# A change to a kernel

A Trainium2 kernel in raw Bass. Each change is traced through the code before it is run; then its result is given, and at the end why.

## The inputs

From the reference program:

~~~python
D_MODEL = 1024
BATCH = 1
SEQ = 256
DEPTH = 1
DEC_BATCH = 8
DEC_SEQ = 8
PAST_LEN = 2048
PAGE_SIZE = 128
RET_HEADS = 4
RET_DK = 128
RET_DV = 256
RET_QK = RET_HEADS * RET_DK
RET_V = RET_HEADS * RET_DV
ROPE_BASE = 10000.0
SSM_INNER = 2 * D_MODEL
SSM_HEADDIM = 64
SSM_HEADS = SSM_INNER // SSM_HEADDIM
SSM_GROUPS = 4
SSM_DSTATE = 128
CONV_WIDTH = 4
CONV_DIM = SSM_INNER + 2 * SSM_GROUPS * SSM_DSTATE
DT_MIN = 0.001
DT_MAX = 0.1
CHUNK = 128
N_EXPERTS = 32
TOP_K = 4
D_FF = D_MODEL
SWIGLU_LIMIT = 7.0
SWIGLU_ALPHA = 1.702
MOE_BLOCK = 128
EPS = 1e-6
IN_PROJ_DIM = 2 * RET_QK + 2 * RET_V + SSM_INNER + CONV_DIM + SSM_HEADS + 2 * D_MODEL
kernel_name = 'retnet_mamba2_gptoss_hybrid_step'
~~~

The reference program's inputs, by name, type and shape:

~~~text
x_prompt: float32 [1, 256, 1024]
x_sample: float32 [8, 8, 1024]
state_ret: float32 [1, 8, 4, 128, 256]
state_ssm: float32 [1, 8, 32, 64, 128]
state_conv: float32 [1, 8, 3, 3072]
norm_mix: float32 [1, 1024]
w_in: float32 [1, 1024, 10272]
ret_norm: float32 [1, 4, 256]
w_out_ret: float32 [1, 1024, 1024]
conv_w: float32 [1, 4, 3072]
conv_b: float32 [1, 3072]
dt_bias: float32 [1, 32]
a_log: float32 [1, 32]
d_skip: float32 [1, 32]
ssm_norm: float32 [1, 2048]
w_out_ssm: float32 [1, 2048, 1024]
w_out: float32 [1, 1024, 1024]
norm_ffn: float32 [1, 1024]
w_router: float32 [1, 1024, 32]
b_router: float32 [1, 32]
w_gate_up: float32 [1, 32, 1024, 2048]
b_gate_up: float32 [1, 32, 2048]
w_down: float32 [1, 32, 1024, 1024]
b_down: float32 [1, 32, 1024]
norm_final: float32 [1024]
~~~

## The kernel

This version passes the check below. Parts that the changes do not touch are left out, as marked.

~~~python
from contextlib import ExitStack, contextmanager
import math
import numpy as np
import concourse.bass as bass
from concourse import mybir
F32 = mybir.dt.float32
BF16 = mybir.dt.bfloat16
I32 = mybir.dt.int32
U32 = mybir.dt.uint32
ALU = mybir.AluOpType
ACT = mybir.ActivationFunctionType
AX = mybir.AxisListType
P = 128
D_MODEL = 1024
SEQ, DEC_BATCH, DEC_SEQ, PAST_LEN = 256, 8, 8, 2048
TOKENS = SEQ + DEC_BATCH * DEC_SEQ
TILES = 3
ROWS = (128, 128, 64)
# ... lines 19 to 21 left out
RET_HEADS, RET_DK, RET_DV = 4, 128, 256
# ... lines 23 to 28 left out
N_EXPERTS, TOP_K, D_FF = 32, 4, 1024
LIMIT, ALPHA = 7.0, 1.702
EPS = 1e-6
KT = D_MODEL // P
CH = 512
COL_Q, COL_V, COL_G, COL_Z = 0, 1024, 2048, 3072
COL_XBC = COL_Z + INNER
COL_DT = COL_XBC + CONV_DIM
# ... lines 37 to 44 stand in the diff
CHUNKS = 6
NOWHERE = float(1 << 20)
NEG = -1.0e30
# ... lines 48 to 50 left out
def constants():
# ... lines 52 to 57 left out
    scale = RET_DK ** -0.5
    def rows(a):
# ... lines 60 to 68 left out
    parts = {
# ... lines 70 to 83 left out
        "seq_cols": np.tile((np.arange(DEC_BATCH)[:, None] == np.arange(NS)[None] // DEC_SEQ).reshape(1, -1), (P, 1)),
        "cos": np.concatenate(list(np.cos(ang)), 1),
        "sin": np.concatenate(list(np.sin(ang)), 1),
        "k_decay": np.exp(lg[None] * (P - 1.0 - np.arange(P)[:, None])) * scale,
# ... lines 88 to 93 stand in the diff
                                np.where(np.arange(P)[None] // NS == np.arange(P)[:, None] // NS,
                                         SEQ + np.arange(P)[None] % NS, -1)], 1),
        "lanes": np.tile(np.arange(P)[None] % LANES, (P, 1)),
# ... lines 97 to 103 left out
    return np.ascontiguousarray(np.concatenate([np.asarray(a, f) for a in parts.values()], 1)), at, n
RET_GAMMA = [1.0 - 2.0 ** (-5.0 - h) for h in range(RET_HEADS)]
class Chain:
    def __init__(self, eng, sem):
        self.eng, self.sem, self.n, self.at = eng, sem, 0, 0
    def link(self, ins):
        ins.then_inc(self.sem, 1)
        self.n += 1
        self.eng.wait_ge(self.sem, self.at + self.n)
# ... lines 113 to 124 left out
def program(nc, x_all, cst, parc, rowp, norm_final, w_in, w_out_ret, w_out_ssm, w_out, w_router,
# ... lines 126 to 128 left out
    with ExitStack() as ctx:
        def sb(name, shape, dt=F32):
            return ctx.enter_context(nc.sbuf_tensor(name, shape, dt))
        def sem(name):
            return ctx.enter_context(nc.semaphore(name))
        CST = sb("CST", [P, CW])
        X = sb("X", [P, TILES, D_MODEL])
# ... lines 136 to 142 left out
        def const(name, width, r=P, start=0):
            return CST[0:r, C[name] + start:C[name] + start + width]
# ... lines 145 to 204 left out
        RMS = small(32)
# ... lines 206 to 221 left out
        squares, variance, deviation = sem("squares"), sem("variance"), sem("deviation")
# ... lines 223 to 263 left out
        def sync_mixer(sp):
            sp.dma_start(X[:, 0:2, :], x_all[0:SEQ, :].rearrange("(t p) d -> p t d", p=P)).then_inc(s_x, 16)
            sp.dma_start(X[0:NS, 2, :], x_all[SAMPLE, :]).then_inc(s_x, 16)
            sp.dma_start(CST[:, :], cst).then_inc(s_cst, 16)
            sp.dma_start(PARC[:, 0:736], parc).then_inc(s_par, 16)
            sp.dma_start(ROWP[:, :, :].rearrange("p a b -> p (a b)"), rowp.to_broadcast([P, 128])).then_inc(s_par, 16)
            sp.dma_start(WDT[:, :, :], w_cols(w_in, COL_DT, SSM_HEADS)).then_inc(s_wdt, 16)
            sp.dma_start(WR[:, :, :], w_cols(w_router, 0, N_EXPERTS)).then_inc(s_wdt, 16)
# ... lines 272 to 349 left out
        def tensor_mixer(pe):
# ... lines 351 to 499 left out
            def retain(t, banks, carried, open_end):
                r = ROWS[t]
                pe.wait_ge(score_ready, t + 1)
                for h in range(RET_HEADS):
                    out = banks[h // 2][0:r, RET_DV * (h % 2):RET_DV * (h % 2 + 1)]
                    v = QKV[0:r, t, 1024 + RET_DV * h:1024 + RET_DV * (h + 1)]
                    if open_end:
                        mm = pe.matmul(out, SM[0:r, h, 0:r], v, start=(h % 2 == 0), stop=False,
                                       skip_group_check=True)
# ... lines 509 to 536 left out
            for g in range(GROUPS):
                pe.matmul(PS[2 + g][0:NS, :], ZERO[:, 0:NS], ZERO[:, :], start=True, stop=False,
                          skip_group_check=True)
# ... lines 540 to 564 left out
            for n in range(6):
                mm = pe.matmul(PS[n][0:NS, :], ZERO[:, 0:NS], ZERO[:, :], start=False, stop=True,
                               skip_group_check=True)
# ... lines 568 to 622 left out
        def scalar_mixer(act, chain):
            summed = 0
            def square_sum(src, r, col, sink):
# ... lines 626 to 629 left out
                act.activation(sink, src, ACT.Square, accum_out=RMS[0:r, col:col + 1]).then_inc(squares, 1)
            act.sem_inc(raw_ready, 8)
            act.sem_inc(gate_evac, 8)
# ... lines 633 to 638 left out
            act.activation(RMS[:, 0:3], RMS[:, 0:3], ACT.Sqrt).then_inc(deviation, 1)
            with act.Fori(0, 3) as j:
                for s in range(2):
                    for m in range(4):
# ... lines 643 to 647 left out
                        act.activation(
                            raw[:, PROMPT_RAW + 1:RAW].rearrange("p (b i) -> p b i", b=DEC_BATCH)[:, :, TAPS - 1:],
                            PS[4 * s + m][:, SAMPLE].rearrange("p (b i) -> p b i", b=DEC_BATCH),
                            ACT.Copy).then_inc(raw_ready, 1)
                act.wait_ge(conv_done, j * 8 + 16)
                v = XBC[:, bass.ds(j * 8, 8), :]
                act.activation(v, v, ACT.Silu).then_inc(silu_xbc, 1)
            act.wait_ge(s_par, 32)
            act.activation(NA, a_log, ACT.Exp).then_inc(na_ready, 1)
            for place, (kind, i) in enumerate(BESIDE_QKV):
                if kind in ("x", "b", "qk"):
# ... lines 659 to 669 left out
                    act.activation(dst, src, ACT.Copy).then_inc(turn_evac, 1)
# ... lines 671 to 713 left out
            act.activation(RMS[:, 4:16], RMS[:, 4:16], ACT.Sqrt).then_inc(deviation, 1)
# ... lines 715 to 722 left out
            for t in range(TILES):
                r = ROWS[t]
                act.wait_ge(s_z_in, 16 * TILES)
                act.activation(Z[0:r, t, :], Z[0:r, t, :], ACT.Silu).then_inc(z_silu, 1)
# ... lines 727 to 732 left out
            act.activation(RMS[:, 16:28], RMS[:, 16:28], ACT.Sqrt).then_inc(deviation, 1)
            with act.Fori(0, 2) as j:
                for s in range(2):
                    for m in range(4):
                        act.wait_ge(gate_mm, j * 8 + (4 * s + m + 1))
                        act.activation(SG[:, bass.ds(j * 8 + (4 * s + m), 1), :].squeeze(1),
                                       PS[4 * s + m][:, 0:TOKENS], ACT.Sigmoid).then_inc(gate_evac, 1)
        def rms_of(dve, chain, lo, hi, width, nth, n_squares):
            v = RMS[:, lo:hi]
            dve.wait_ge(squares, n_squares)
            dve.tensor_scalar(v, v, 1.0 / width, EPS, ALU.mult, ALU.add).then_inc(variance, 1)
            dve.wait_ge(deviation, nth)
            chain.link(dve.reciprocal(v, v))
        def vector_mixer(dve, chain):
            dve.sem_inc(conv_done, 8)
            dve.sem_inc(upd_evac, 2)
            dve.sem_inc(sil_used, 2)
            dve.sem_inc(ob_evac, 4)
            dve.memset(RMS, 1.0).then_inc(rms_init, 1)
# ... lines 752 to 794 left out
            dve.tensor_scalar(CUM, ECUM, 1.0, None, ALU.add).then_inc(dt_w, 1)
# ... lines 796 to 806 left out
            def rotate(t):
# ... lines 808 to 817 left out
                dve.tensor_tensor(hi, parts[2], parts[3], ALU.add).then_inc(rotated, 1)
# ... lines 819 to 856 left out
            def weigh(u):
# ... lines 858 to 862 left out
                dve.tensor_tensor(v, v, cb.unsqueeze(1).to_broadcast([r, HPG, r]), ALU.mult).then_inc(wts_ready, 1)
            def spread(ap):
                return heads(ap, HPG, HEADDIM)
            def by_head(ap):
                return ap.rearrange("p (h n) -> p h n", h=HPG)
            def take(u):
# ... lines 869 to 872 left out
                if t == 2:
                    dve.tensor_tensor(XS[0:r, t, cols], XS[0:r, t, cols], PS[5][0:r, :], ALU.add).then_inc(y_evac, 1)
                    return
                chain.link(dve.tensor_tensor(XS[0:r, t, cols], XS[0:r, t, cols], PS[5][0:r, :], ALU.add))
                if t == 1:
# ... lines 878 to 882 left out
                    dve.tensor_tensor(SSM_PR[:, cols], SSM_PR[:, cols], PS[7][:, :], ALU.add).then_inc(y_evac, 1)
# ... lines 884 to 983 left out
            for n in range(8):
                dve.wait_ge(oa_mm, n + 1)
                dve.tensor_tensor(SG[:, n, :], SG[:, n, :], PS[n][:, 0:TOKENS], ALU.mult).then_inc(oa_evac, 1)
            dve.wait_ge(oa_evac, 8)
            with chain.fori(2, 4) as j:
                for s in range(2):
                    for m in range(2):
# ... lines 991 to 995 left out
                        dve.tensor_tensor(MERGED[:, bass.ds(j * 4 + i, 1), :].squeeze(1), a, b,
                                          ALU.add).then_inc(ob_evac, 1)
# ... lines 998 to 1005 left out
        def pool_mixer(pool, chain):
            pool.sem_inc(tails_done, 8)
# ... lines 1008 to 1073 left out
        CMP = region(32768, MAX_OVER * N_EXPERTS).rearrange("p (b e) -> p b e", e=N_EXPERTS)
        ROWS_OF = X[:, :, :].rearrange("p t n -> p (t n)")
        XG, ACTB, GLU, LIN = (ROWS_OF[:, 512 * n:512 * (n + 1)] for n in range(4))
        XTE, ACTT = (ROWS_OF[:, 512 * n:512 * (n + 1)].rearrange("p (q h n) -> p q h n", q=4, h=2) for n in (4, 5))
        YB, SILU = region(32768, 512), region(33280, 512)
        SPREAD = [region(33792 + 384 * s, 384) for s in range(2)]
# ... lines 1080 to 1083 left out
        def temp(n):
            nonlocal o
            o += n
            assert o <= 3072
            return TEMPS[:, o - n:o]
# ... lines 1089 to 1093 left out
        IDX8F = tiles(temp(24), 8)
# ... lines 1095 to 1099 left out
        MOVED = tiles(temp(96), 32)
        COUNT = temp(32)
        OVER_OF = temp(32)
        OVER_TO = temp(32)
        FIRST_OVER = temp(32)
        PICKED = temp(384).rearrange("p (t k e) -> p t k e", t=TILES, k=TOP_K)
        IN_COL = temp(12 * BLOCK_COLS).rearrange("p (t k n) -> p t k n", t=TILES, k=TOP_K)
        LANE_K = tiles(temp(12), 4)
# ... lines 1108 to 1117 stand in the diff
        TOKEN_F = temp(BLOCK_COLS)
        GATE_OF = temp(BLOCK_COLS)
        TOKEN = temp(BLOCK_COLS).bitcast(I32)
# ... lines 1121 to 1157 stand in the diff
            return w.rearrange("(h p q) n -> p h q n", h=2, q=4)[:, c // 2, 2 * (c % 2):2 * (c % 2) + 2, :]
        def down_rows(w, c):
            return w.rearrange("(h p q) n -> p h q n", h=2, q=4)[:, c, :, :]
        def up_slot(n):
            return RING[n % SLOTS].rearrange("p (q n) -> p q n", q=2)
# ... lines 1163 to 1210 stand in the diff
                sp.dma_start(y_out[TOK0[t]:TOK0[t] + r, :], OUT[0:r, t, :]).then_inc(s_y, 16)
            sp.wait_ge(s_y, 16 * TILES)
        def tensor_experts(pe):
# ... lines 1214 to 1255 left out
            def turn(src, bank, done):
                by_row = src.rearrange("p (c q) -> p q c", q=4)
                for q in range(4):
                    mm = pe.transpose(quads(bank)[:, q, :], by_row[:, q, :], ident)
                mm.then_inc(done, 1)
            def bias(bank, chosen, at):
# ... lines 1262 to 1268 stand in the diff
                        for h in range(2):
# ... lines 1270 to 1356 stand in the diff
                    at = 152 + 4 * h + n
                    act.dma_start(PARC[32 * n:32 * n + 32, 736 + 4 * h:740 + 4 * h],
# ... lines 1359 to 1361 left out
            for n in range(3):
                rows = slice(32 * n, 32 * n + 32)
                act.dma_start(BIAS_F32[rows, 0:2 * D_FF], b_gate_up).then_inc(s_bias, 16)
                act.dma_start(BIAS_F32[rows, 2 * D_FF:3 * D_FF], b_down).then_inc(s_bias, 16)
            for t in range(TILES):
                r = ROWS[t]
                act.wait_ge(x1_ready, 3 + t + 1)
                act.wait_ge(squares, 27 + t)
                act.activation(SQ[0:r, :], X[0:r, t, :], ACT.Square,
                               accum_out=RMS[0:r, 28 + t:29 + t]).then_inc(squares, 1)
            act.wait_ge(variance, 4)
# ... lines 1373 to 1411 stand in the diff
            for t in range(TILES):
                r = ROWS[t]
                dve.tensor_scalar(H2[0:r, t, :], X[0:r, t, :], RMS[0:r, 28 + t:29 + t], None,
                                  ALU.mult).then_inc(h2_ready, 1)
            for n in range(6):
                t, k0 = n // 2, 4 * (n % 2)
                r = ROWS[t]
                dve.wait_ge(turn3_mm, n + 1)
# ... lines 1420 to 1426 stand in the diff
            for t in range(TILES):
                r = ROWS[t]
# ... lines 1429 to 1447 left out
            dve.tensor_scalar(GATE[NS:P, 2, :], RMS[NS:P, 0:TOP_K], 0.0, None, ALU.mult).then_inc(gate_arg, 1)
# ... lines 1449 to 1458 left out
            for n in range(2, -(-TOKENS // LANES)):
                dve.scalar_tensor_tensor(RANK_DIV, RANK, float(LANES * n), RANK_DIV, ALU.is_ge, ALU.add)
                chain.link(dve.scalar_tensor_tensor(OVER_OF, COUNT, float(LANES * n), OVER_OF, ALU.is_gt, ALU.add))
# ... lines 1462 to 1479 stand in the diff
                ins = dve.tensor_tensor(IN_COL[:, t, :, :],
                                        const("blocks", BLOCK_COLS).unsqueeze(1).to_broadcast([P, TOP_K, BLOCK_COLS]),
                                        heads(BLOCK_K[:, t, :], TOP_K, BLOCK_COLS), ALU.is_equal)
            chain.link(ins)
            for t in range(TILES):
                dve.tensor_scalar(IN_BLOCK[:, t, :, 0, :], IN_COL[:, t, :, :], const("token", 1, P, t), None, ALU.mult)
                ins = dve.tensor_tensor(IN_BLOCK[:, t, :, 1, :], IN_COL[:, t, :, :],
                                        heads(GATE[:, t, :], TOP_K, BLOCK_COLS), ALU.mult)
            ins.then_inc(places_ready, 1)
# ... lines 1489 to 1548 stand in the diff
                                                   NF[0:r, CH * h:CH * (h + 1)], ALU.mult, ALU.mult)
                ins.then_inc(out_ready, 1)
        def pool_experts(pool, chain):
# ... lines 1552 to 1554 left out
            for n in range(1, 3):
# ... lines 1556 to 1559 left out
                for m in range(n, 3):
                    ins = pool.tensor_copy(BIAS[parts[m], :], BIAS_F32[parts[m], :])
# ... lines 1562 to 1587 stand in the diff
            sync_mixer(sp)
            sync_experts(sp)
# ... lines 1590 to 1667 left out
~~~

## The check

Each version is built for the chip and then run in the instruction-level simulator with its race detector on. The run must end, and the outputs must be finite and agree with the reference within bounds. A version can fail by a data race, a semaphore race, a deadlock, NaN or inf, wrong values, a read of memory that it has not written, or a refusal by the build. The simulator fills memory that was never written with NaN and refuses most reads of bytes that still belong to an earlier tile.

## Change 1, to the kernel above

~~~diff
--- before.py
+++ after.py
@@ -37,8 +37,8 @@
 COL_GATES = COL_DT + SSM_HEADS
 LANES = 64
 MAX_OVER = 20
-TAIL = 1 + MAX_OVER
-BLOCK_COLS = N_EXPERTS + MAX_OVER
+LOOP_COLS = 2 + MAX_OVER
+BLOCK_COLS = LOOP_COLS + N_EXPERTS - 1
 SLOTS = 8
 SLOT = 4096
 PHYS = (6, 7, 2, 3, 4, 5, 0, 1)
@@ -88,6 +88,8 @@
         "k_decay_s": rows(np.exp(lg[None] * (DEC_SEQ - 1.0 - loc[:, None])) * scale),
         "seq_rows": rows(np.arange(NS)[:, None] // DEC_SEQ == np.arange(DEC_BATCH)[None]),
         "experts": np.tile(np.arange(N_EXPERTS)[None], (P, 1)),
+        "first_col": np.tile(np.where(np.arange(N_EXPERTS) == 0, 0, LOOP_COLS - 1 + np.arange(N_EXPERTS))[None],
+                             (P, 1)),
         "blocks": np.tile(np.arange(BLOCK_COLS)[None], (P, 1)),
         "token": np.concatenate([(TOK0[t] + np.arange(P))[:, None] + 1 for t in range(TILES)], 1),
         "iota": np.concatenate([np.tile(np.arange(SEQ)[None], (P, 1)),
@@ -1108,10 +1110,11 @@
         BLOCK_K = tiles(temp(12), 4)
         GATE = tiles(temp(12), 4)
         GSUM = temp(3)
-        EXPERT_F = temp(TAIL)
-        EXPERT = temp(TAIL).bitcast(I32)
-        N_TAIL = temp(1).bitcast(I32)
-        SELECT = temp(TAIL // 2 + 1).bitcast(BF16)
+        EXPERT_F = temp(LOOP_COLS)
+        NO_MORE = temp(LOOP_COLS - 1)
+        NEXT = temp(LOOP_COLS - 1).bitcast(I32)
+        N_LOOP = temp(1).bitcast(I32)
+        SELECT = temp(LOOP_COLS // 2 + 1).bitcast(BF16)
         SELECT_OF = temp(N_EXPERTS // 2).bitcast(BF16)
         SELB = temp(LANES // 2).bitcast(BF16)
         EMPTY = temp(BLOCK_COLS)
@@ -1121,37 +1124,49 @@
         GATHER_AT = temp(1).bitcast(I32)
         h2_dram = nc.dram_tensor("normalized_rows", (TOKENS, D_MODEL), F32).ap()
         s_bias, s_nf, s_h2, s_rows = sem("biases_in"), sem("norm_final_in"), sem("h2_out"), sem("norm_rows_in")
+        s_first = [sem(f"slot_{n}_in_loop") for n in range(CHUNKS)]
         s_slot = [sem(f"slot_{n}_in") for n in range(SLOTS)]
-        gathered, s_y = sem("gathered"), sem("y_out_done")
+        s_last = sem("last_half_in")
+        s_y = sem("y_out_done")
         bias_ready, h2_ready, turn3_mm, h2t_ready, logits_mm = (
             sem("bias_ready"), sem("h2_ready"), sem("turn3_mm"), sem("h2t_ready"), sem("logits_mm"))
         taken_ready, rank_mm, acc_init, places_ready, lists_mm, lists_ready = (
             sem("taken_ready"), sem("rank_mm"), sem("acc_init"), sem("places_ready"), sem("lists_mm"),
             sem("lists_ready"))
         gate_arg, gate_exp = sem("gate_arg"), sem("gate_exp")
-        slot_used, spread_mm, act_turned, x_turned = (
-            sem("slot_used"), sem("spread_mm"), sem("act_turned"), sem("x_turned"))
-        x_ready, glu_ready, lin_ready, silu_ready, act_ready, actt_ready = (
-            sem("x_ready"), sem("glu_ready"), sem("lin_ready"), sem("silu_ready"), sem("act_ready"),
-            sem("actt_ready"))
-        y_ready, select_ready, spread_ready = sem("y_ready"), sem("select_ready"), sem("spread_ready")
-        end_squares, end_var, end_dev, out_ready = (
-            sem("end_squares"), sem("end_variance"), sem("end_deviation"), sem("out_ready"))
+        class Steps:
+            def __init__(self, part):
+                self.gathered, self.x_turned, self.x_ready = (
+                    sem(part + "gathered"), sem(part + "x_turned"), sem(part + "x_ready"))
+                self.slot_used, self.glu_ready, self.lin_ready, self.silu_ready = (
+                    sem(part + "slot_used"), sem(part + "glu_ready"), sem(part + "lin_ready"),
+                    sem(part + "silu_ready"))
+                self.act_ready, self.act_turned, self.actt_ready = (
+                    sem(part + "act_ready"), sem(part + "act_turned"), sem(part + "actt_ready"))
+                self.y_ready, self.spread_ready, self.spread_mm = (
+                    sem(part + "y_ready"), sem(part + "spread_ready"), sem(part + "spread_mm"))
+        loop, line = Steps("loop_"), Steps("line_")
+        select_ready = sem("select_ready")
+        end_mm, end_squares, end_var, end_dev, out_ready = (
+            sem("end_mm"), sem("end_squares"), sem("end_variance"), sem("end_deviation"), sem("out_ready"))
         xg_ready, index_set, index_seen = sem("xg_ready"), sem("index_set"), sem("index_seen")
         ACC = PS[0:5]
         G_BANK, L_BANK, Y_BANK = PS[5], PS[6], PS[7]
         LAST = N_EXPERTS - 1
-        LAST_CHUNK = CHUNKS * LAST
+        CHUNKS_ALL = CHUNKS * LAST
         def up_chunk(e):
-            return 0 if e == 0 else CHUNKS * e - 2
+            return {1: 0, 2: CHUNKS}.get(e, CHUNKS * e - 8)
         def down_chunk(e):
-            return CHUNKS * e + 8 if e < LAST - 1 else CHUNKS * e + 4
+            return {1: 4, LAST: CHUNKS_ALL - 2}.get(e, CHUNKS * e + 2)
         def up_done(e):
             return up_chunk(e) + 4
         def down_done(e):
             return down_chunk(e) + 2
         def landed(chunk):
-            return s_slot[chunk % SLOTS], 16 * (chunk // SLOTS + 1)
+            assert chunk >= CHUNKS
+            return s_slot[chunk % SLOTS], 16 * (chunk // SLOTS + (1 if chunk % SLOTS >= CHUNKS else 0))
+        def column(e):
+            return LOOP_COLS + e - 1
         def halves(bank):
             return bank[:, :].rearrange("p (q h n) -> p q h n", q=4, h=2)
         def up_rows(w, c):
@@ -1163,48 +1178,54 @@
         def down_slot(n):
             return RING[n % SLOTS].rearrange("p (q n) -> p q n", q=4)
         def sync_experts(sp):
+            def load_first(c, up, down, done):
+                if c < 4:
+                    sp.dma_start(up_slot(c), up_rows(up, c)).then_inc(done, 16)
+                else:
+                    sp.dma_start(down_slot(c), down_rows(down, c - 4)).then_inc(done, 16)
             def load(chunk):
-                for e in range(N_EXPERTS):
+                for e in range(2, N_EXPERTS):
                     if up_chunk(e) <= chunk < up_chunk(e) + 4:
                         c = chunk - up_chunk(e)
                         sp.dma_start(up_slot(chunk), up_rows(w_gate_up[e], c)).then_inc(s_slot[chunk % SLOTS], 16)
                         return
-                    if e < LAST and down_chunk(e) <= chunk < down_chunk(e) + 2:
+                    if down_chunk(e) <= chunk < down_chunk(e) + 2:
                         c = chunk - down_chunk(e)
-                        sp.dma_start(down_slot(chunk), down_rows(w_down[e], c)).then_inc(s_slot[chunk % SLOTS], 16)
+                        slot, rows = down_slot(chunk), down_rows(w_down[e], c)
+                        if chunk == CHUNKS_ALL - 1:
+                            sp.dma_start(slot[:, 0:2, :], rows[:, 0:2, :]).then_inc(s_slot[chunk % SLOTS], 16)
+                            sp.dma_start(slot[:, 2:4, :], rows[:, 2:4, :]).then_inc(s_last, 16)
+                        else:
+                            sp.dma_start(slot, rows).then_inc(s_slot[chunk % SLOTS], 16)
                         return
             sp.wait_ge(turn2_evac, 18)
-            load(0)
-            load(1)
+            for c in range(2):
+                load_first(c, w_gate_up[0], w_down[0], s_first[c])
             sp.wait_ge(ob_evac, 4 + 8)
-            for n in range(2, 6):
-                load(n)
+            for c in range(2, CHUNKS):
+                load_first(c, w_gate_up[0], w_down[0], s_first[c])
             sp.wait_ge(out_mm, 3)
-            load(6)
+            load(CHUNKS)
             sp.wait_ge(out_mm, 6)
-            load(7)
+            load(CHUNKS + 1)
             sp.wait_ge(h2_ready, TILES)
             sp.dma_start(h2_dram[0:SEQ, :].rearrange("(t p) d -> p t d", p=P), H2[:, 0:2, :]).then_inc(s_h2, 16)
             sp.dma_start(h2_dram[SAMPLE, :], H2[0:NS, 2, :]).then_inc(s_h2, 16)
             sp.wait_ge(s_h2, 32)
             sp.wait_ge(turn3_mm, 6)
             sp.dma_start(NF, norm_final.to_broadcast([P, D_MODEL])).then_inc(s_nf, 16)
-            for n in range(SLOTS, LAST_CHUNK):
-                sp.wait_ge(slot_used, n - SLOTS + 1)
-                load(n)
             sp.wait_ge(lists_ready, 1)
-            n_tail = sp.value_load(N_TAIL[0:1, 0:1], min_val=1, max_val=TAIL)
-            with sp.Fori(0, n_tail) as j:
-                e = sp.value_load(EXPERT[0:1, bass.ds(j, 1)], min_val=0, max_val=N_EXPERTS - 1)
+            n_loop = sp.value_load(N_LOOP[0:1, 0:1], min_val=1, max_val=1 + MAX_OVER)
+            with sp.Fori(0, n_loop) as j:
+                e = sp.value_load(NEXT[0:1, bass.ds(j, 1)], min_val=0, max_val=N_EXPERTS - 1)
                 up = w_gate_up[bass.ds(e, 1), :, :].squeeze(0)
                 down = w_down[bass.ds(e, 1), :, :].squeeze(0)
                 for c in range(CHUNKS):
-                    n = LAST_CHUNK + c
-                    sp.wait_ge(slot_used, j * CHUNKS + (n - CHUNKS + 1))
-                    if c < 4:
-                        sp.dma_start(up_slot(n), up_rows(up, c)).then_inc(s_slot[n % SLOTS], 16)
-                    else:
-                        sp.dma_start(down_slot(n), down_rows(down, c - 4)).then_inc(s_slot[n % SLOTS], 16)
+                    sp.wait_ge(loop.slot_used, j * CHUNKS + (c + 1))
+                    load_first(c, up, down, s_first[c])
+            for n in range(SLOTS, CHUNKS_ALL):
+                sp.wait_ge(line.slot_used, n - SLOTS + 1)
+                load(n)
             for t in range(TILES):
                 r = ROWS[t]
                 sp.wait_ge(out_ready, t + 1)
@@ -1262,7 +1283,7 @@
                 for h in range(2):
                     pe.matmul(bank[LANES * h:LANES * (h + 1), :], chosen, BIAS[0:96, at + CH * h:at + CH * (h + 1)],
                               start=True, stop=False, tile_position=(0, LANES * h))
-            def up_part(n, c):
+            def up_part(n, c, done):
                 for q in range(2):
                     x = XTE[:, 2 * (c % 2) + q, c // 2, :]
                     for bank, at in ((G_BANK, 0), (L_BANK, D_FF)):
@@ -1270,87 +1291,112 @@
                             mm = pe.matmul(bank[LANES * h:LANES * (h + 1), :], x,
                                            up_slot(n)[:, q, at + CH * h:at + CH * (h + 1)], start=False,
                                            stop=(c == 3 and q == 1), tile_position=(0, LANES * h))
-                mm.then_inc(slot_used, 1)
-            def down_part(n, c):
+                mm.then_inc(done, 1)
+            def down_part(n, c, done, rest=None):
                 for q in range(4):
+                    if q == 2 and rest is not None:
+                        pe.wait_ge(rest, 16)
                     for h in range(2):
                         mm = pe.matmul(Y_BANK[LANES * h:LANES * (h + 1), :], ACTT[:, q, c, :],
                                        down_slot(n)[:, q, CH * h:CH * (h + 1)], start=False,
                                        stop=(c == 1 and q == 3), tile_position=(0, LANES * h))
-                mm.then_inc(slot_used, 1)
-            def spread(s):
+                mm.then_inc(done, 1)
+            def spread(s, done=None):
                 for t in range(2):
                     for h in range(2):
                         rows = slice(LANES * h, LANES * (h + 1))
-                        pe.matmul(ACC[2 * t + h][:, :], SPREAD[s][rows, P * t:P * (t + 1)], YB[rows, :],
-                                  start=False, stop=True, skip_group_check=True)
-                return pe.matmul(ACC[4][:, :], SPREAD[s][:, 2 * P:3 * P], YB, start=False, stop=True,
-                                 skip_group_check=True)
+                        mm = pe.matmul(ACC[2 * t + h][:, :], SPREAD[s][rows, P * t:P * (t + 1)], YB[rows, :],
+                                       start=False, stop=True, skip_group_check=True)
+                        if done is not None:
+                            mm.then_inc(done, 1)
+                mm = pe.matmul(ACC[4][:, :], SPREAD[s][:, 2 * P:3 * P], YB, start=False, stop=True,
+                               skip_group_check=True)
+                if done is not None:
+                    mm.then_inc(done, 1)
+                return mm
             def one_hot(e):
                 return SELECT_OF[0:96, e:e + 1].to_broadcast([96, LANES])
+            pe.wait_ge(lists_ready, 1)
+            n_loop = pe.value_load(N_LOOP[0:1, 0:1], min_val=1, max_val=1 + MAX_OVER)
+            pe.wait_ge(bias_ready, 1)
+            with pe.Fori(0, n_loop) as j:
+                pe.wait_ge(loop.gathered, j * 16 + 16)
+                turn(XG, L_BANK, loop.x_turned)
+                pe.wait_ge(select_ready, j + 1)
+                bias(G_BANK, SELB[0:96, :], 0)
+                pe.wait_ge(loop.x_ready, j + 1)
+                bias(L_BANK, SELB[0:96, :], D_FF)
+                for c in range(4):
+                    pe.wait_ge(s_first[c], j * 16 + 16)
+                    up_part(c, c, loop.slot_used)
+                bias(Y_BANK, SELB[0:96, :], 2 * D_FF)
+                pe.wait_ge(loop.act_ready, j + 1)
+                turn(ACTB, G_BANK, loop.act_turned)
+                pe.wait_ge(loop.actt_ready, j + 1)
+                for c in range(2):
+                    pe.wait_ge(s_first[4 + c], j * 16 + 16)
+                    down_part(4 + c, c, loop.slot_used)
+                pe.wait_ge(loop.y_ready, j + 1)
+                pe.wait_ge(loop.spread_ready, j + 1)
+                spread(0).then_inc(loop.spread_mm, 1)
+            def turn_next_x(e):
+                pe.wait_ge(line.gathered, 16 * e)
+                if e >= 2:
+                    pe.wait_ge(line.lin_ready, e - 1)
+                turn(XG, L_BANK, line.x_turned)
+            def up(e):
+                if e >= 2:
+                    pe.wait_ge(line.actt_ready, e - 1)
+                bias(G_BANK, one_hot(e), 0)
+                pe.wait_ge(line.x_ready, e)
+                bias(L_BANK, one_hot(e), D_FF)
+                for c in range(4):
+                    n = up_chunk(e) + c
+                    if n < CHUNKS:
+                        pe.wait_ge(s_first[n], n_loop * 16 + 16)
+                    else:
+                        pe.wait_ge(*landed(n))
+                    up_part(n, c, line.slot_used)
             def down(e):
-                pe.wait_ge(actt_ready, e + 1)
-                if e >= 1:
-                    pe.wait_ge(y_ready, e)
+                pe.wait_ge(line.actt_ready, e)
+                if e >= 2:
+                    pe.wait_ge(line.y_ready, e - 1)
                 bias(Y_BANK, one_hot(e), 2 * D_FF)
                 for c in range(2):
-                    pe.wait_ge(*landed(down_chunk(e) + c))
-                    down_part(down_chunk(e) + c, c)
-            def combine(e):
-                pe.wait_ge(y_ready, e + 1)
-                pe.wait_ge(spread_ready, e + 1)
-                spread(e % 2).then_inc(spread_mm, 1)
-            pe.wait_ge(lists_ready, 1)
-            pe.wait_ge(bias_ready, 1)
-            pe.wait_ge(gathered, 16)
-            turn(XG, L_BANK, x_turned)
-            for e in range(LAST):
-                if e >= 1:
-                    pe.wait_ge(actt_ready, e)
-                bias(G_BANK, one_hot(e), 0)
-                pe.wait_ge(x_ready, e + 1)
-                bias(L_BANK, one_hot(e), D_FF)
-                for c in range(4):
-                    pe.wait_ge(*landed(up_chunk(e) + c))
-                    up_part(up_chunk(e) + c, c)
-                if e >= 1:
+                    n = down_chunk(e) + c
+                    if n < CHUNKS:
+                        pe.wait_ge(s_first[n], n_loop * 16 + 16)
+                    else:
+                        pe.wait_ge(*landed(n))
+                    down_part(n, c, line.slot_used, s_last if n == CHUNKS_ALL - 1 else None)
+            def turn_act(e):
+                pe.wait_ge(line.act_ready, e)
+                turn(ACTB, G_BANK, line.act_turned)
+            def combine(e, done=None):
+                pe.wait_ge(line.y_ready, e)
+                pe.wait_ge(line.spread_ready, e)
+                mm = spread(e % 2, done)
+                if done is None:
+                    mm.then_inc(line.spread_mm, 1)
+            turn_next_x(1)
+            up(1)
+            turn_act(1)
+            turn_next_x(2)
+            down(1)
+            for e in range(2, N_EXPERTS):
+                up(e)
+                if e >= 3:
                     down(e - 1)
-                pe.wait_ge(act_ready, e + 1)
-                turn(ACTB, G_BANK, act_turned)
-                if e < LAST - 1:
-                    pe.wait_ge(gathered, 16 * (e + 2))
-                    pe.wait_ge(lin_ready, e + 1)
-                    turn(XG, L_BANK, x_turned)
-                if e >= 1:
-                    combine(e - 1)
-            down(LAST - 1)
+                turn_act(e)
+                if e < LAST:
+                    turn_next_x(e + 1)
+                if e >= 4:
+                    combine(e - 2)
+                if e == 2:
+                    combine(1)
             combine(LAST - 1)
-            n_tail = pe.value_load(N_TAIL[0:1, 0:1], min_val=1, max_val=TAIL)
-            with pe.Fori(0, n_tail) as j:
-                pe.wait_ge(gathered, j * 16 + 16 * (LAST + 1))
-                pe.wait_ge(lin_ready, j + LAST)
-                turn(XG, L_BANK, x_turned)
-                pe.wait_ge(select_ready, j + 1)
-                pe.wait_ge(actt_ready, j + LAST)
-                bias(G_BANK, SELB[0:96, :], 0)
-                pe.wait_ge(x_ready, j + LAST + 1)
-                bias(L_BANK, SELB[0:96, :], D_FF)
-                for c in range(4):
-                    n = LAST_CHUNK + c
-                    pe.wait_ge(s_slot[n % SLOTS], j * 16 + 16 * (n // SLOTS + 1))
-                    up_part(n, c)
-                pe.wait_ge(act_ready, j + LAST + 1)
-                turn(ACTB, G_BANK, act_turned)
-                pe.wait_ge(y_ready, j + LAST)
-                bias(Y_BANK, SELB[0:96, :], 2 * D_FF)
-                pe.wait_ge(actt_ready, j + LAST + 1)
-                for c in range(2):
-                    n = LAST_CHUNK + 4 + c
-                    pe.wait_ge(s_slot[n % SLOTS], j * 16 + 16 * (n // SLOTS + 1))
-                    down_part(n, c)
-                pe.wait_ge(y_ready, j + LAST + 1)
-                pe.wait_ge(spread_ready, j + LAST + 1)
-                spread(LAST % 2).then_inc(spread_mm, 1)
+            down(LAST)
+            combine(LAST, end_mm)
         def scalar_experts(act, chain):
             for h in range(2):
                 for n in range(4):
@@ -1373,39 +1419,51 @@
             act.activation(RMS[:, 28:31], RMS[:, 28:31], ACT.Sqrt).then_inc(deviation, 1)
             act.wait_ge(gate_arg, 1)
             act.activation(GATE, GATE, ACT.Exp).then_inc(gate_exp, 1)
-            def silu():
-                act.activation(SILU, GLU, ACT.Silu, scale=ALPHA).then_inc(silu_ready, 1)
-            def act_out():
-                act.activation(ACTT, halves(G_BANK), ACT.Copy, scale=1.0 / ALPHA).then_inc(actt_ready, 1)
-            def y_block():
-                act.activation(YB, Y_BANK[:, :], ACT.Copy).then_inc(y_ready, 1)
-            for e in range(LAST):
-                act.wait_ge(glu_ready, e + 1)
-                silu()
-                if e >= 1:
-                    act.wait_ge(slot_used, down_done(e - 1))
-                    y_block()
-                act.wait_ge(act_turned, e + 1)
-                act_out()
-            act.wait_ge(slot_used, down_done(LAST - 1))
-            y_block()
-            n_tail = act.value_load(N_TAIL[0:1, 0:1], min_val=1, max_val=TAIL)
-            with act.Fori(0, n_tail) as j:
-                act.wait_ge(glu_ready, j + LAST + 1)
-                silu()
-                act.wait_ge(act_turned, j + LAST + 1)
-                act_out()
-                act.wait_ge(slot_used, j * CHUNKS + (LAST_CHUNK + 6))
-                y_block()
-                act.wait_ge(spread_mm, j + LAST + 1)
+            def silu(of):
+                act.activation(SILU, GLU, ACT.Silu, scale=ALPHA).then_inc(of.silu_ready, 1)
+            def act_out(of):
+                act.activation(ACTT, halves(G_BANK), ACT.Copy, scale=1.0 / ALPHA).then_inc(of.actt_ready, 1)
+            def y_block(of):
+                act.activation(YB, Y_BANK[:, :], ACT.Copy).then_inc(of.y_ready, 1)
+            act.wait_ge(lists_ready, 1)
+            n_loop = act.value_load(N_LOOP[0:1, 0:1], min_val=1, max_val=1 + MAX_OVER)
+            with act.Fori(0, n_loop) as j:
+                act.wait_ge(loop.glu_ready, j + 1)
+                silu(loop)
+                act.wait_ge(loop.act_turned, j + 1)
+                act_out(loop)
+                act.wait_ge(loop.slot_used, j * CHUNKS + 6)
+                y_block(loop)
+                act.wait_ge(loop.spread_mm, j + 1)
+            def y_out_of(e):
+                act.wait_ge(line.slot_used, down_done(e))
+                if e >= 2:
+                    act.wait_ge(line.spread_mm, e - 1)
+                y_block(line)
+            for e in range(1, N_EXPERTS):
+                act.wait_ge(line.glu_ready, e)
+                silu(line)
+                if e >= 3:
+                    y_out_of(e - 1)
+                act.wait_ge(line.act_turned, e)
+                act_out(line)
+                if e == 1:
+                    y_out_of(1)
+            act.wait_ge(squares, 30)
+            act.activation(RMS[:, 12:13], RMS[:, 28:29], ACT.Sqrt)
+            y_out_of(LAST)
             for t in range(TILES):
                 r = ROWS[t]
                 for h in range(2):
+                    act.wait_ge(end_mm, 2 * t + h + 1 if t < 2 else 5)
                     src = ACC[2 * t + h][:, :] if t < 2 else ACC[4][NS * h:NS * (h + 1), :]
                     act.activation(SINK[2 * t + h][0:r, :], src, ACT.Square,
                                    accum_out=RMS[0:r, 2 * t + h:2 * t + h + 1]).then_inc(end_squares, 1)
-            act.wait_ge(end_var, 1)
-            act.activation(RMS[:, 8:11], RMS[:, 8:11], ACT.Sqrt).then_inc(end_dev, 1)
+                if t >= 1:
+                    act.wait_ge(end_var, t)
+                    act.activation(RMS[:, 7 + t:8 + t], RMS[:, 7 + t:8 + t], ACT.Sqrt).then_inc(end_dev, 1)
+            act.wait_ge(end_var, TILES)
+            act.activation(RMS[:, 10:11], RMS[:, 10:11], ACT.Sqrt).then_inc(end_dev, 1)
         def vector_experts(dve, chain):
             rms_of(dve, chain, 28, 31, D_MODEL, 4, 30)
             dve.wait_ge(bias_ready, 1)
@@ -1420,7 +1478,7 @@
                 dve.tensor_tensor(H2T[:, k0:k0 + 4, TOK0[t]:TOK0[t] + r], quads(PS[n])[:, :, 0:r],
                                   heads(norm_ffn[:, k0:k0 + 4], 4, r), ALU.mult).then_inc(h2t_ready, 1)
             dve.memset(RANK, 0.0)
-            dve.memset(EXPERT_F[:, 0:1], float(LAST))
+            dve.memset(EXPERT_F[:, 0:1], 0.0)
             dve.tensor_scalar(SELECT_OF[0:96, :], const("experts", N_EXPERTS, 96), const("mod32", 1, 96), None,
                               ALU.is_equal)
             chain.link(dve.memset(CHOSEN, 0.0))
@@ -1462,18 +1520,18 @@
             dve.scalar_tensor_tensor(LANE, RANK_DIV, -float(LANES), RANK, ALU.mult, ALU.add)
             chain.link(dve.tensor_tensor_scan(OVER_TO, const("ones", N_EXPERTS), OVER_OF, 0.0, ALU.mult, ALU.add))
             chain.link(dve.tensor_tensor(FIRST_OVER, OVER_TO, OVER_OF, ALU.subtract))
-            chain.link(dve.scalar_tensor_tensor(FIRST_OVER, FIRST_OVER, float(LAST), const("experts", N_EXPERTS),
-                                                ALU.add, ALU.subtract))
+            chain.link(dve.tensor_tensor(FIRST_OVER, FIRST_OVER, const("first_col", N_EXPERTS), ALU.subtract))
             chain.link(dve.tensor_tensor(MOVED, RANK_DIV, FIRST_OVER.unsqueeze(1).to_broadcast([P, TILES, 32]),
                                          ALU.add))
             chain.link(dve.scalar_tensor_tensor(MOVED, RANK_DIV, 0.0, MOVED, ALU.is_gt, ALU.mult))
+            chain.link(dve.tensor_tensor(MOVED, MOVED, const("first_col", N_EXPERTS).unsqueeze(1).to_broadcast(
+                [P, TILES, 32]), ALU.add))
             for src, dst in ((LANE, LANE_K), (MOVED, BLOCK_K)):
                 for t in range(TILES):
                     ins = dve.tensor_tensor(PICKED[:, t, :, :], CHOSEN[:, t, :, :],
                                             src[:, t, :].unsqueeze(1).to_broadcast([P, TOP_K, N_EXPERTS]), ALU.mult)
                 chain.link(ins)
                 chain.link(dve.tensor_reduce(dst, PICKED, AX.X, ALU.add))
-            chain.link(dve.tensor_tensor(BLOCK_K, BLOCK_K, IDX8F[:, :, 0:TOP_K], ALU.add))
             for t in range(TILES):
                 dve.tensor_tensor(IN_LANE[:, t, :, :], const("lanes", P).unsqueeze(1).to_broadcast([P, TOP_K, P]),
                                   heads(LANE_K[:, t, :], TOP_K, P), ALU.is_equal)
@@ -1489,60 +1547,60 @@
             dve.wait_ge(s_h2, 32)
             chain.link(dve.tensor_tensor(CMP, OVER_TO.unsqueeze(1).to_broadcast([P, MAX_OVER, N_EXPERTS]),
                                          heads(const("blocks", MAX_OVER), MAX_OVER, N_EXPERTS), ALU.is_le))
-            chain.link(dve.tensor_reduce(EXPERT_F[:, 1:TAIL], CMP, AX.X, ALU.add))
-            dve.tensor_scalar(SELECT[0:96, 0:TAIL], EXPERT_F[0:96, :], const("mod32", 1, 96), None, ALU.is_equal)
-            dve.tensor_scalar(EXPERT[0:1, :], EXPERT_F[0:1, :], float(N_EXPERTS - 1), None, ALU.min)
-            dve.tensor_scalar(N_TAIL[0:1, :], OVER_TO[0:1, N_EXPERTS - 1:N_EXPERTS], 1.0, None, ALU.add)
+            chain.link(dve.tensor_reduce(EXPERT_F[:, 1:1 + MAX_OVER], CMP, AX.X, ALU.add))
+            chain.link(dve.memset(EXPERT_F[:, 1 + MAX_OVER:], float(N_EXPERTS)))
+            dve.tensor_scalar(SELECT[0:96, 0:LOOP_COLS], EXPERT_F[0:96, :], const("mod32", 1, 96), None, ALU.is_equal)
+            chain.link(dve.tensor_scalar(NO_MORE[0:1, :], EXPERT_F[0:1, 1:], float(N_EXPERTS), -float(LAST),
+                                         ALU.is_ge, ALU.mult))
+            dve.tensor_tensor(NEXT[0:1, :], EXPERT_F[0:1, 1:], NO_MORE[0:1, :], ALU.add)
+            dve.tensor_scalar(N_LOOP[0:1, :], OVER_TO[0:1, N_EXPERTS - 1:N_EXPERTS], 1.0, None, ALU.add)
             dve.wait_ge(lists_mm, 1)
             dve.tensor_copy(GATE_OF, PS[5][:, BLOCK_COLS:2 * BLOCK_COLS])
             chain.link(dve.tensor_scalar(EMPTY, PS[5][:, 0:BLOCK_COLS], 0.0, NOWHERE, ALU.is_equal, ALU.mult))
             chain.link(dve.scalar_tensor_tensor(TOKEN_F, PS[5][:, 0:BLOCK_COLS], -1.0, EMPTY, ALU.add, ALU.add))
             dve.tensor_scalar(TOKEN, TOKEN_F, 2.0, const("half", 1), ALU.mult, ALU.add).then_inc(lists_ready, 1)
             dve.wait_ge(lists_ready, 1)
-            def x_out():
+            def x_out(of):
                 weight = norm_rows.unsqueeze(3).to_broadcast([P, 4, 2, LANES])
-                dve.tensor_tensor(XTE, halves(L_BANK), weight, ALU.mult).then_inc(x_ready, 1)
-            def limits(done):
-                dve.tensor_scalar(GLU, G_BANK[:, :], LIMIT, None, ALU.min).then_inc(glu_ready, 1)
-                dve.tensor_scalar(LIN, L_BANK[:, :], LIMIT, -LIMIT, ALU.min, ALU.max).then_inc(lin_ready, 1)
-                dve.wait_ge(lin_ready, done)
-                dve.wait_ge(silu_ready, done)
-                dve.scalar_tensor_tensor(ACTB, LIN, 1.0, SILU, ALU.add, ALU.mult).then_inc(act_ready, 1)
-            def spread_of(s, token, gate):
+                dve.tensor_tensor(XTE, halves(L_BANK), weight, ALU.mult).then_inc(of.x_ready, 1)
+            def limits(of, done):
+                dve.tensor_scalar(GLU, G_BANK[:, :], LIMIT, None, ALU.min).then_inc(of.glu_ready, 1)
+                dve.tensor_scalar(LIN, L_BANK[:, :], LIMIT, -LIMIT, ALU.min, ALU.max).then_inc(of.lin_ready, 1)
+                dve.wait_ge(of.lin_ready, done)
+                dve.wait_ge(of.silu_ready, done)
+                dve.scalar_tensor_tensor(ACTB, LIN, 1.0, SILU, ALU.add, ALU.mult).then_inc(of.act_ready, 1)
+            def spread_of(of, s, token, gate):
                 dve.tensor_scalar(SPREAD[s], const("iota", 3 * P), token, gate, ALU.is_equal,
-                                  ALU.mult).then_inc(spread_ready, 1)
+                                  ALU.mult).then_inc(of.spread_ready, 1)
             dve.wait_ge(s_rows, 128)
-            dve.wait_ge(x_turned, 1)
-            x_out()
-            for e in range(LAST):
-                if e >= 2:
-                    dve.wait_ge(spread_mm, e - 1)
-                spread_of(e % 2, TOKEN_F[:, e:e + 1], GATE_OF[:, e:e + 1])
-                dve.wait_ge(slot_used, up_done(e))
-                limits(e + 1)
-                if e < LAST - 1:
-                    dve.wait_ge(x_turned, e + 2)
-                    x_out()
-            n_tail = dve.value_load(N_TAIL[0:1, 0:1], min_val=1, max_val=TAIL)
-            with dve.Fori(0, n_tail) as j:
-                dve.wait_ge(spread_mm, j + LAST)
+            n_loop = dve.value_load(N_LOOP[0:1, 0:1], min_val=1, max_val=1 + MAX_OVER)
+            with dve.Fori(0, n_loop) as j:
                 dve.tensor_copy(SELB[0:96, :],
                                 SELECT[0:96, bass.ds(j, 1)].to_broadcast([96, LANES])).then_inc(select_ready, 1)
-                spread_of(LAST % 2, TOKEN_F[:, bass.ds(j + LAST, 1)], GATE_OF[:, bass.ds(j + LAST, 1)])
-                dve.wait_ge(x_turned, j + LAST + 1)
-                x_out()
-                dve.wait_ge(slot_used, j * CHUNKS + (LAST_CHUNK + 4))
-                limits(j + LAST + 1)
-                dve.wait_ge(spread_mm, j + LAST + 1)
+                dve.wait_ge(loop.x_turned, j + 1)
+                x_out(loop)
+                spread_of(loop, 0, TOKEN_F[:, bass.ds(j, 1)], GATE_OF[:, bass.ds(j, 1)])
+                dve.wait_ge(loop.slot_used, j * CHUNKS + 4)
+                limits(loop, j + 1)
+                dve.wait_ge(loop.spread_mm, j + 1)
+            for e in range(1, N_EXPERTS):
+                dve.wait_ge(line.x_turned, e)
+                x_out(line)
+                if e >= 3:
+                    dve.wait_ge(line.spread_mm, e - 2)
+                spread_of(line, e % 2, TOKEN_F[:, column(e):column(e) + 1], GATE_OF[:, column(e):column(e) + 1])
+                dve.wait_ge(line.slot_used, up_done(e))
+                limits(line, e)
             dve.wait_ge(s_nf, 16)
-            dve.wait_ge(end_squares, 6)
-            chain.link(dve.tensor_tensor(RMS[:, 8:11], RMS[:, 0:6].rearrange("p (t h) -> p t h", h=2)[:, :, 0],
-                                         RMS[:, 0:6].rearrange("p (t h) -> p t h", h=2)[:, :, 1], ALU.add))
-            dve.tensor_scalar(RMS[:, 8:11], RMS[:, 8:11], 1.0 / D_MODEL, EPS, ALU.mult, ALU.add).then_inc(end_var, 1)
-            dve.wait_ge(end_dev, 1)
-            chain.link(dve.reciprocal(RMS[:, 8:11], RMS[:, 8:11]))
-            for t in range(TILES):
-                r = ROWS[t]
+            for t in range(TILES):
+                r = ROWS[t]
+                dve.wait_ge(end_squares, 2 * t + 2)
+                chain.link(dve.tensor_tensor(RMS[:, 8 + t:9 + t], RMS[:, 2 * t:2 * t + 1],
+                                             RMS[:, 2 * t + 1:2 * t + 2], ALU.add))
+                dve.tensor_scalar(RMS[:, 8 + t:9 + t], RMS[:, 8 + t:9 + t], 1.0 / D_MODEL, EPS,
+                                  ALU.mult, ALU.add).then_inc(end_var, 1)
+                dve.wait_ge(end_dev, t + 1)
+                chain.link(dve.reciprocal(RMS[:, 8 + t:9 + t], RMS[:, 8 + t:9 + t]))
                 for h in range(2):
                     src = ACC[2 * t + h][:, :] if t < 2 else ACC[4][NS * h:NS * (h + 1), :]
                     ins = dve.scalar_tensor_tensor(OUT[0:r, t, CH * h:CH * (h + 1)], src, RMS[0:r, 8 + t:9 + t],
@@ -1562,26 +1620,29 @@
                 if n == 1:
                     chain.link(ins)
             ins.then_inc(bias_ready, 1)
-            def gather(index):
+            def gather(of, index):
                 pool.indirect_dma_start(out=XG, out_offset=None, in_=h2_dram.rearrange("t (h n) -> (t h) n", h=2),
                                         in_offset=bass.IndirectOffsetOnAxis(ap=index, axis=0),
-                                        bounds_check=2 * TOKENS - 1, oob_is_err=False).then_inc(gathered, 16)
+                                        bounds_check=2 * TOKENS - 1, oob_is_err=False).then_inc(of.gathered, 16)
             pool.wait_ge(acc_init, 1)
             pool.memset(XG, 0.0).then_inc(xg_ready, 1)
             pool.wait_ge(s_h2, 32)
             pool.wait_ge(xg_ready, 1)
             pool.wait_ge(lists_ready, 1)
-            gather(TOKEN[:, 0:1])
-            for e in range(1, LAST):
-                pool.wait_ge(x_turned, e)
-                gather(TOKEN[:, e:e + 1])
-            n_tail = pool.value_load(N_TAIL[0:1, 0:1], min_val=1, max_val=TAIL)
-            with pool.Fori(0, n_tail) as j:
-                pool.wait_ge(x_turned, j + LAST)
-                pool.tensor_copy(GATHER_AT, TOKEN[:, bass.ds(j + LAST, 1)]).then_inc(index_set, 1)
+            gather(loop, TOKEN[:, 0:1])
+            n_loop = pool.value_load(N_LOOP[0:1, 0:1], min_val=1, max_val=1 + MAX_OVER)
+            with pool.Fori(0, n_loop) as j:
+                pool.wait_ge(loop.x_turned, j + 1)
+                pool.tensor_copy(GATHER_AT, TOKEN[:, bass.ds(j + 1, 1)]).then_inc(index_set, 1)
                 pool.wait_ge(index_set, j + 1)
                 pool.sem_inc(index_seen, 1)
-                gather(GATHER_AT)
+                gather(loop, GATHER_AT)
+            pool.wait_ge(loop.gathered, n_loop * 16 + 16)
+            pool.sem_inc(index_seen, 1)
+            for e in range(1, N_EXPERTS):
+                if e >= 2:
+                    pool.wait_ge(line.x_turned, e - 1)
+                gather(line, TOKEN[:, column(e):column(e) + 1])
         block = ctx.enter_context(nc.Block())
         @block.sync
         def _(sp):
~~~

### Trace

1. The diff in order.
 - Constants: `LOOP_COLS` = 22 and `BLOCK_COLS` = 22 + 32 - 1 = 53 (was 52); new table "first_col".
 - Temps: `EXPERT_F` grows to 22, `NO_MORE` and `NEXT` (21 each) appear, and `N_LOOP` and `SELECT` change.
 - Semaphores: `s_first[6]`, `s_last`, `end_mm`, and two `Steps` sets, `loop` and `line`; chunk numbering and `landed` change.
 - SP: ring slots 0 to 5 are fed in the loop, then chunks 8 to 185; the last chunk is split.
 - PE: a dynamic loop (expert 0 and overflow) comes first, then straight code for experts 1 to 31, with changed places for `down` and `combine`; banks PS[0:5], 5, 6, 7.
 - ACT: the same split; `YB` now waits on `line.spread_mm`; the final norm is done per tile.
 - DVE: `FIRST_OVER`, `MOVED`, lists, then both parts; `SPREAD[0]` and `SPREAD[1]`.
 - Pool: gathers into `XG` through `GATHER_AT`, then the line columns.

2. Does the column arithmetic agree? `column(e)` = 22 + e - 1, so e=1 gives 22 and e=31 gives 52. "first_col" is 0 for expert 0 and 21 + e otherwise, which is the same. With RANK_DIV = 0, `MOVED` becomes first_col. With RANK_DIV = d, it becomes d + exclusive overflow - first_col + first_col, so overflow starts at column 1. Column 21 is past every overflow block: 1280 choices in blocks that each need more than 64 give at most 19. The columns close. `BLOCK_K` on the padding rows depends on list matmuls in left-out lines; nothing is inferred there.

3. Are the new small tables written before use? `EXPERT_F` column 0 is memset to 0, columns 1 to 20 come from the reduce, and column 21 is memset to 32 under `chain.link`. `NO_MORE` is -31 where the value is at least 32, so `NEXT` turns 32 into expert 1. `NEXT` index j reaches at most 20 of 21 entries. `SELECT` has 12 words, or 24 bf16, for 22 values. The later DVE instruction carrying `lists_ready` publishes them, behind linked instructions. All legal SBUF operands.

4. Loop trip j=0: the pre-issued gather gives `loop.gathered` 16; PE turns, takes chunks 0 to 3 (`loop.slot_used` 4), turns `ACTB`, and takes the down chunks (6). DVE waits for 4 and ACT for 6. A middle trip, j=1, needs 10 and 12, matching `j * CHUNKS + 4` and `+ 6`. `YB`, `SELB` and `SPREAD[0]` are rewritten only after `loop.spread_mm` j+1. `GATHER_AT` is rewritten only after the next `x_turned`, which follows the completed gather. No fault in the loop.

5. Last loop trip: Pool gathers column n_loop, an empty one, and the total is 16 * (n_loop + 1), exactly the wait before the line gathers. SP's last trip loads expert 1 into slots 0 to 5, bringing each `s_first` to 16 * (n_loop + 1), which `up(1)` and `down(1)` await. The handover holds.

6. Chunk order: up(1) 0-3, down(1) 4-5, up(2) 6-9, up(3) 10-13, down(2) 14-15, up(4) 16-19, down(3) 20-21; at the end up(31) 178-181, down(30) 182-183, down(31) 184-185. PE's calls follow that order. `landed(8)` is 16 and `landed(14)` is 32; `landed(185)` on slot 1 is 16 * 23 = 368, for chunks 9, 17, ..., 185. The second half of 185 is guarded by `s_last`. SP reloads a slot after `n - SLOTS + 1` uses. Weights are ordered.

7. Do the straight-line waits among PE, ACT and DVE make progress? The PE order in the loop body is `up(e)`, `down(e - 1)` for e >= 3, `turn_act(e)`, `turn_next_x(e + 1)`, then `if e >= 4: combine(e - 2)` and `if e == 2: combine(1)`. `line.spread_mm` rises by one per combine. DVE's order is `x_turned` e, `x_out(line)`, `if e >= 3: dve.wait_ge(line.spread_mm, e - 2)`, `spread_of`, `wait_ge(line.slot_used, up_done(e))`, `limits(line, e)`.
 - e=1: DVE has no spread wait and makes act_ready 1; PE does `turn_act(1)`, turns x for 2, and does `down(1)`; ACT's `y_out_of(1)` gives y_ready 1.
 - e=2: DVE again has no spread wait and makes act_ready 2; PE reaches `combine(1)`: spread_mm 1.
 - e=3: DVE needs spread_mm 1, which is there, and produces act_ready 3. ACT's `y_out_of(2)` needs slot_used 16, from down(2), and spread_mm 1; y_ready 2 follows. PE does `turn_act(3)` and `turn_next_x(4)`, and no combine, since 3 satisfies neither condition.

8. e=4: PE turned x for it at e=3, so DVE gets x_turned 4, writes `XTE` (x_ready 4), and then waits for `line.spread_mm` >= 2. The count is 1. The second increment is `combine(2)`, placed in PE's e=4 body after `turn_act(4)`. PE completes `up(4)` and `down(3)` (y_ready 2 is present), then `turn_act(4)` runs `pe.wait_ge(line.act_ready, 4)`. That count comes only from `limits(line, 4)`, which DVE issues after its spread wait.

9. Could another increment free either side? `line.spread_mm` is incremented only in `combine` with `done is None`; the loop's spread increments `loop.spread_mm`. `line.act_ready` comes only from `limits(line, ...)`. PE cannot pass its wait: per the Trainium skill's TensorE page only LDWEIGHTS is pulled ahead, and matmuls keep program order. DVE's queue is strict FIFO as well. ACT stands at `glu_ready` 4, also made by `limits(4)`. The cycle is closed: DVE waits for combine(2), PE for act_ready 4.

10. Remaining places, briefly: `YB` is protected by ACT's wait `spread_mm` e - 1. On its own that wait would be satisfiable at e=4, since silu(4) precedes it; only DVE's earlier position fails. The final norm gives `end_mm` five increments, with waits 1 to 4 and 5, and `end_var` and `end_dev` alternate through 3. The ACT table warm-up writes RMS column 12, which the printed tail does not read.

11. Weighing: the lists, loop handover, ring and tail close on the printed lines. The cycle at expert 4 depends on no data or timing and is reached on every schedule, before any output is stored. The forecast is a deadlock, with DVE at `line.spread_mm` >= 2 and PE at `line.act_ready` >= 4.

Verdict before the run: it deadlocks (chance of passing: 3 in 100).

### Result

The version deadlocked.

~~~text
DeadlockException: Deadlock detected!
simulate(): machine quiescent with 17 timeline(s) still parked — deadlock:
  Core 0: PE waits for DVE, DVE waits for PE.
  The program has branches, so an instruction said to be still to come may never run.
  Core 0: PE is stuck at I-2706 (Matmult, kernel.py:1280): line_act_ready (Sem238) is 3 and must be >= 4. DVE I-7229 (TensorScalarPtr, kernel.py:1571) would add 1, but comes 4 instructions after I-7223, where DVE is stuck; 27 more instructions would add to it.
  Core 0: DVE is stuck at I-7223 (TensorScalarPtr
~~~

## Trying a fix

Step 8 found this cycle. PE's `line_act_ready` at 3, needing 4, is its `turn_act(4)` wait; DVE at I-7223, cut in the message, is `spread_of` for expert 4 behind `line.spread_mm` >= 2. `limits` must precede that wait; moving it keeps PE's order.

~~~diff
--- before.py
+++ after.py
@@ -1587,9 +1587,9 @@
                 dve.wait_ge(line.x_turned, e)
                 x_out(line)
+                dve.wait_ge(line.slot_used, up_done(e))
+                limits(line, e)
                 if e >= 3:
                     dve.wait_ge(line.spread_mm, e - 2)
                 spread_of(line, e % 2, TOKEN_F[:, column(e):column(e) + 1], GATE_OF[:, column(e):column(e) + 1])
-                dve.wait_ge(line.slot_used, up_done(e))
-                limits(line, e)
             dve.wait_ge(s_nf, 16)
             for t in range(TILES):
~~~

`limits(line, e)` now releases `turn_act(e)` and `turn_next_x(e + 1)`, so PE reaches `combine(e - 2)`, whose `spread_ready` is already present. Its increment frees DVE for `spread_of(e)` before PE needs it two experts later. The guard on both `SPREAD` buffers stays, and all counts are unchanged through expert 31. The per-tile ending was never reached; an alias of its output buffers in left-out lines is the main remaining risk. Chance of passing: 84 in 100.

The patched version passed the check.

The run confirms that the deadlock is gone and the outputs agree in the simulator; the patched version was not run on a chip. The patch cures the fault and keeps the guard on `SPREAD[e % 2]`. It gives up building `spread_of(e)` during `up(e)`. So "`limits` must precede that wait" holds only while PE's order is kept: by the printed waits, placing `combine(e - 2)` before `turn_act(e)` would also break the cycle (not run). "Two experts later" fails for experts 1, 30 and 31: `combine(1)` stands at e=2.

## Why change 1 failed

The deciding rule comes from the code: two engines must not each wait, ahead of the instruction that makes the increment the other needs, for an increment that the other makes only after its own wait. Before the change, DVE waited for `spread_mm` e - 1 at expert e, and `combine(e - 2)`, which made that count, stood in PE's body for e - 1. The Trainium skill's hang-debugging page lists an unsatisfiable set of semaphore waits among the usual causes. A chip would therefore hang too (not run).

The trace in hindsight. The forecast of the trace was right, and steps 7 to 9 decided it. Step 2 left the `BLOCK_K` padding rows open because of left-out lines. Step 11's "before any output is stored" holds for `y_out` in the printed code, but stores of other outputs would stand in left-out lines. The patched version leaves the lists, loop handover, chunk ring and tail unchanged and passed, so in the simulator those doubts, and the try's doubt about an alias of the output buffers, gave no failure.

To carry over. When a software pipeline's steps are moved to a later trip on one engine, take the consumer's wait count in each of the first trips and check that its increment does not stand behind a wait for something that the consumer makes only after its own wait, including trips that the new conditionals skip. A wait on what the consumer made earlier does no harm.
